# A change to a kernel

A Trainium2 kernel in raw Bass. Each change is traced through the code before it is run; then its result is given, and at the end why.

## The inputs

From the reference program:

~~~python
D_MODEL = 1024
BATCH = 1
SEQ = 512
DEPTH = 1
HEAD_DIM = 64
A_HEADS = 8
A_KV_HEADS = 2
A_WINDOW = 128
B_HEADS = 8
B_KV_GROUPS = 2
CMP_BLOCK = 32
CMP_STRIDE = 16
CMP_HIDDEN = 256
SLC_BLOCK = 64
SLC_TOPK = 16
NSA_WINDOW = 512
NUM_BUCKETS = 32
MAX_DISTANCE = 128
D_FF = 2816
CONV_WIDTH = 3
Q_BLOCK = 128
EPS = 1e-6
NEG = -1e30
BIG = 1e30
A_Q_DIM = A_HEADS * HEAD_DIM
A_KV_DIM = A_KV_HEADS * HEAD_DIM
B_Q_DIM = B_HEADS * HEAD_DIM
B_KV_DIM = B_KV_GROUPS * HEAD_DIM
B_GATE_DIM = 3 * B_HEADS
IN_SPLITS = (A_Q_DIM, A_KV_DIM, A_KV_DIM, B_Q_DIM, B_KV_DIM, B_KV_DIM, B_KV_DIM, B_KV_DIM, B_KV_DIM, B_KV_DIM, B_GATE_DIM, D_MODEL, D_MODEL)
IN_DIM = sum(IN_SPLITS)
IN_OFFSETS = tuple(int(o) for o in np.cumsum(IN_SPLITS)[:-1])
MEM_TOKENS = 256
ROPE_THETA = 10000.0
RMS_EPS = 1e-6
NEG_INF = -1e30
MLA_HEADS = 8
Q_LORA = 256
KV_LORA = 128
MLA_NOPE = 64
MLA_ROPE = 32
MLA_QK = MLA_NOPE + MLA_ROPE
MLA_V = 64
MLA_W = MLA_HEADS * MLA_V
DIFF_HEADS = 4
DIFF_D = 32
def setup_inputs(seed=0):
    out = dict(first_inputs(seed))
    for name, value in second_inputs(seed + 1).items():
        if name != "x":
            out[name + "_2"] = value
    return out
def setup_inputs(seed=0):
    import zlib
    import numpy as np
    out = dict(_drawn_inputs(seed))
    spreads = {}
    factors = {'norm_mix': 8.0,
     'attn_sinks': 8.0,
     'cmp_pos_k': 8.0,
     'norm_ffn': 3.42,
     'conv_b': 6.588,
     'norm_g_2': 8.0,
     'mla_q_norm_g_2': 8.0,
     'mla_kv_norm_g_2': 8.0,
     'mla_qn_g_2': 8.0,
     'mla_kn_g_2': 8.0,
     'diff_qn_g_2': 8.0,
     'diff_kn_g_2': 8.0,
     'diff_lambda_2': 3.683,
     'diff_subln_g_2': 8.0,
     'mem_norm_g_2': 8.0,
     'mem_qn_g_2': 8.0,
     'mem_kn_g_2': 8.0}
    for name, (base, spread) in spreads.items():
        noise = np.random.default_rng([zlib.crc32(name.encode()), seed]).standard_normal(out[name].shape)
        drawn = base * np.exp(spread * noise) if base else spread * noise
        out[name] = __import__('jax').numpy.asarray(drawn.astype(out[name].dtype))
    for name, factor in factors.items():
        out[name] = (out[name] * factor).astype(out[name].dtype)
    return out
~~~

## The kernel

This version passes the check below. Parts that the changes do not touch are left out, as marked.

~~~python
import math
import numpy as np
import concourse.bass as bass
from concourse import mybir
F = mybir.dt.float32
R = mybir.dt.float32r
I32 = mybir.dt.int32
ALU = mybir.AluOpType
ACT = mybir.ActivationFunctionType
AX = mybir.AxisListType
P = 128
SEQ = 512
# ... lines 13 to 15 left out
DH = 64
# ... lines 17 to 37 left out
UNIT = {}
NU = 0
for _n, _c in _PLAN:
    UNIT[_n] = NU
# ... lines 42 to 68 left out
class Chain:
    def __init__(self, eng, sem):
        self.eng, self.sem, self.n = eng, sem, 0
    def link(self, ins):
        self.n += 1
        ins.then_inc(self.sem, 1)
        self.eng.wait_ge(self.sem, self.n)
def build(nc, t, out):
    from contextlib import ExitStack
    ctx = ExitStack()
    with ctx:
        def sb(name, shape, dt=F):
            return ctx.enter_context(nc.sbuf_tensor(name, shape, dt))
        def sem(name):
            return ctx.enter_context(nc.semaphore(name))
# ... lines 84 to 87 left out
        with nc.sbuf_tensor("FX", [P, 8, SEQ], F) as FX:
# ... lines 89 to 99 left out
        RAW = sb("RAW", [P, 2, 1024])
        WHI = sb("WHI", [P, 2, 1024], R)
# ... lines 102 to 120 left out
        PS = ctx.enter_context(nc.psum_tensor("PS", [P, 8, SEQ], F))
# ... lines 122 to 132 left out
        def hi(tile):
            return BHI[:, tile, :] if tile < 24 else HHI[:, tile - 24, :] if tile < 32 else XR[:, 2 * (tile - 32), :]
        def lo(tile):
            return BLO[:, tile, :] if tile < 24 else HLO[:, tile - 24, :] if tile < 32 else XR[:, 2 * (tile - 32) + 1, :]
        def part(w, tile):
            return (hi, lo)[w](tile)
# ... lines 139 to 149 left out
        ld_x = [sem(f"ld_x{j}") for j in range(4)]
        ld_cols, ld_small, ld_mem, ld_bias = sem("ld_cols"), sem("ld_small"), sem("ld_mem"), [sem("ld_bias0"), sem("ld_bias1")]
        ld_oh, ld_tbl, ld_cmp, st_rows, ld_w2 = sem("ld_oh"), sem("ld_tbl"), sem("ld_cmp"), sem("st_rows"), sem("ld_w2")
        raw_loaded = [sem("raw_loaded0"), sem("raw_loaded1")]
        split_hi, split_lo, unit_used = sem("split_hi"), sem("split_lo"), sem("unit_used")
        consts, dve_step, act_step = sem("consts"), sem("dve_step"), sem("act_step")
        n_sq, n_acc, n_tot, n_rin, n_rstd, n_hi, n_lo, scaled = [sem("norm_" + s) for s in
            ("sq", "acc", "tot", "rin", "rstd", "hi", "lo", "scaled")]
        SCALED = dict(proj=0, merge=11, ffn=19, z=19 + 2 * NF)
        ga_done, ga_sig, ua_half, ua_done, ld_xr = [sem(s) for s in ("ga_done", "ga_sig", "ua_half", "ua_done", "ld_xr")]
        spread, mem_sq = sem("spread"), sem("mem_sq")
        mem_hi, mem_lo, mem_acc, mem_rows, mem_tot, mem_rin, mem_rstd = [sem("mem_" + s) for s in
            ("hi", "lo", "acc", "rows", "tot", "rin", "rstd")]
        r_fin, r_out, r_in = sem("r_fin"), sem("r_out"), sem("r_in")
        mla_sq = sem("mla_sq")
        oh_mm, oh_ev, tbl_ready = sem("oh_mm"), sem("oh_ev"), sem("tbl_ready")
        ang_ready = sem("ang_ready")
        sin_ready = sem("sin_ready")
# ... lines 168 to 173 stand in the diff
        gelu_done, gelu_t, gelu_copied, cmp_mm, cmp_hi, cmp_lo = [sem(s) for s in
            ("gelu_done", "gelu_t", "gelu_copied", "cmp_mm", "cmp_hi", "cmp_lo")]
        merge_act, merge_dve = sem("merge_act"), sem("merge_dve")
        x1_done, x2_done = sem("x1_done"), sem("x2_done")
        ffn_act, ffn_dve = sem("ffn_act"), sem("ffn_dve")
        h_tok, h_sq, h_v, h_rin, h_rs, h_nrm, h_tr, h_hi, h_lo = [sem("head_" + s) for s in
            ("tok", "sq", "v", "rin", "rs", "nrm", "tr", "hi", "lo")]
        z_done, lam_sum, lam_exp, vm_hi = [sem(s) for s in ("z_done", "lam_sum", "lam_exp", "vm_hi")]
        y_out, stored = sem("y_out"), sem("stored")
        stacked = [sem(f"stacked{h}") for h in range(4)]
        paired = [sem(f"paired{h}") for h in range(4)]
        diag = sem("diag")
        x_fin, x_out, x_in, m_tok = sem("x_fin"), sem("x_out"), sem("x_in"), sem("m_tok")
        ATT = {g: {s: sem(f"{g}_{s}") for s in
                   ("scores", "biased", "exped", "normed", "turned", "p_hi", "p_lo", "pv", "y_f", "y_hi", "y_lo")}
               for g in ("ab", "late")}
        dm_sq, dm_tot, dm_rin, dm_rstd, dm_spread, dm_read, dm_y, dm_hi, dm_lo, k_mm = [sem(s) for s in
            ("dm_sq", "dm_tot", "dm_rin", "dm_rstd", "dm_spread", "dm_read", "dm_y", "dm_hi", "dm_lo", "k_mm")]
        LATE_ORDER = [("mla", 0), ("mla", 1), ("diff", 0), ("mla", 2), ("mla", 3), ("diff", 1), ("mla", 4), ("diff", 2),
                      ("mla", 5), ("diff", 3), ("mla", 6), ("mem", 0), ("mem", 1), ("mem", 2), ("mem", 3), ("mla", 7)]
        CAUSAL = dict(spans=[(0, 128), (0, 256), (0, 384), (0, 512)], place=[(0, 0), (2, 0), (0, 128), (1, 0)],
# ... lines 195 to 199 left out
        MEMORY = dict(spans=[(0, 256)] * 4, place=[(0, 0), (0, 256), (1, 0), (1, 256)], groups=[[0, 1], [2, 3]])
        V_AT = 11
        PT_AB = (14, 18)
        KC = 0
# ... lines 204 to 221 left out
        for y, (blk, r, g) in enumerate(heads):
            rows = slice(g * DH, g * DH + DH)
# ... lines 224 to 234 left out
        DQ, DK, DV, MQ, MK, MV, Y_DM, Y_MEM, PT_DM, CQ, CKV = 20, 8, 10, 12, 22, 23, 20, 12, (0, 1280), (16, 15), 14
# ... lines 236 to 239 left out
        for h in range(4):
            for m in range(2):
                dv = whole(DV, 2).rearrange("p (t n) -> p t n", t=NT)
                dm.append(dict(kind="bias", h=h, stack=STACK[h][2 * m:2 * m + 2],
# ... lines 244 to 246 left out
                               bank=6 + h % 2, first=m == 1, last=m == 1, mode=("hold", "sub")[m], diff=True, **CAUSAL))
        for h in range(4):
            rows = slice(64 * (h % 2), 64 * (h % 2) + 64)
            mv = whole(MV).rearrange("p (t n) -> p t n", t=2)
            dm.append(dict(kind="bias", b0=[0, 0, 0, 0], h=h, pair=(lo(24 + h), lo(28 + h)),
                           v=lambda kb, h=h, mv=mv: mv[:, kb, (h // 2) * P:(h // 2 + 1) * P],
                           nkb=2, kb=lambda kb: (0, SEQ), scale=64 ** -0.5, y=4 + h, rows=rows,
                           ytile=Y_MEM + h // 2, ztile=6 + h // 2, bank=6 + h % 2, first=True, last=True, **MEMORY))
        mla = []
        for h in range(NH):
            mla.append(dict(kind="bias", q=[part(w, LQ + h)[0:96] for w in (0, 1)],
# ... lines 258 to 260 left out
                            y=h, rows=slice(64 * (h % 2), 64 * (h % 2) + 64), ytile=LQ + h // 2, ztile=h // 2,
                            bank=6 + h % 2, first=True, last=True, latent=True, **CAUSAL))
        LATE = [m for n, h in LATE_ORDER for m in (dm[2 * h:2 * h + 2] if n == "diff" else dm[8 + h:9 + h] if n == "mem" else [mla[h]])]
        for n, m in enumerate([m for m in LATE if m["last"]]):
            m["y"], m["bank"] = n, 6 + n % 2
        for maps in (ab, LATE):
            n = ng = nt = 0
            s_bank, t_bank = {}, {}
            for i, m in enumerate(maps):
                m["g0"], m["t0"] = ng, nt
                m["s_free"], m["t_free"] = [], []
                for g, qs in enumerate(m["groups"]):
                    b = m["place"][qs[0]][0]
                    m["s_free"].append(s_bank.get(b))
                    ng += 1
                    s_bank[b] = ("biased", ng)
                    if m.get("mode") != "hold":
                        m["t_free"].append(t_bank.get(b))
# ... lines 279 to 281 left out
                m["n0"] = m["t0"] - max(0, i - 8) if maps is ab else m["t0"] - len([n for n in maps[:i] if "latent" in n or "pair" in n])
                m["i"], m["prev"] = i, maps[i - 1]
                m["slot"] = i % 3 if maps is LATE else (i + 2) % 3 if i >= 9 else i % 2
                m["held"] = [n for n in maps[:i] if n["slot"] == m["slot"]][-1:]
                m["prev2"] = max([n["t1"] for n in maps[:i] if n["slot"] == m["slot"]], default=0)
                if m.get("mode") != "hold":
                    n += 1
# ... lines 289 to 294 stand in the diff
                    at += nk
        for m in LATE:
            m["pack"] = True
        GROUP = {"ab": (ab, PT_AB), "late": (LATE, PT_DM)}
        def diff_tile(maps, i):
            if 0 <= i < len(maps) and maps[i].get("diff") and maps[i]["last"] and maps[i]["h"] % 2:
                return maps[i]["h"] // 2
            return None
        LAST_THIRD = max(m["i"] for m in LATE if m["slot"] == 2)
        DIFF_AT = [m["i"] for m in LATE if m.get("diff") and m["last"] and m["h"] % 2]
        DIFF_BANK = [LATE[DIFF_AT[0]]["bank"], 5]
        def prob(m):
            if m["slot"] == 2 and "latent" not in m and "diff" not in m and "pair" not in m:
# ... lines 308 to 337 left out
        def late(g, tiles, kpart, bank, tb):
# ... lines 339 to 406 left out
        def _(sp):
# ... lines 408 to 410 left out
            sp.dma_start(RAW[:, 1, :], t["wstream"][1]).then_inc(raw_loaded[1], 16)
            sp.dma_start(RW[:, :], bass.AP(t["rows"].tensor, 0, [[0, P], [1, NROW]])).then_inc(ld_small, 16)
            sp.dma_start(POS[:, :], t["pos"]).then_inc(ld_small, 16)
            w = t["wstream"]
            for c in range(2, UNIT["wout"] + 1):
# ... lines 416 to 435 left out
                sp.dma_start(dst, src).then_inc(raw_loaded[c % 2], 16)
            def stream_pairs(first, last, back):
                with sp.Fori(first, last) as i:
                    for s in range(2):
                        sp.wait_ge(split_lo, 2 * i + (s - 1))
                        sp.dma_start(RAW[:, s, :], t["wstream"][2 * i + (s - back)]).then_inc(raw_loaded[s], 16)
            def stream_one(c, at):
                sp.wait_ge(split_lo, c - 1)
                sp.dma_start(RAW[:, c % 2, :], w[at]).then_inc(raw_loaded[c % 2], 16)
# ... lines 445 to 450 left out
            def stack_heads():
                sp.wait_ge(h_lo, 4)
                sp.wait_ge(unit_used, UNIT["wout2"] - 1)
                for h in range(4):
                    if h == 3:
                        sp.wait_ge(unit_used, UNIT["wout2"])
                        sp.wait_ge(ATT["late"]["scores"], mla[2]["g1"])
                    for m in range(2):
                        f = 64 * (h % 2) + 32 * m
                        rows = slice(f, f + 32)
                        for at in range(4):
                            to = slice(32 * at, 32 * at + 32)
                            sp.dma_start(STACK[h][2 * m][to, :].bitcast(F), part(at % 2, DQ + h // 2)[rows, :].bitcast(F)).then_inc(stacked[h], 16)
                            sp.dma_start(STACK[h][2 * m + 1][to, :].bitcast(F), part(at // 2, DK + h // 2)[rows, :].bitcast(F)).then_inc(stacked[h], 16)
            def pair_heads():
                sp.wait_ge(h_lo, 8)
                sp.wait_ge(ATT["late"]["scores"], dm[3]["g1"])
                for h in range(4):
                    rows = slice(64 * (h % 2), 64 * (h % 2) + 64)
                    for w in range(2):
                        to = slice(64 * w, 64 * w + 64)
                        sp.dma_start(lo(24 + h)[to, :].bitcast(F), part(w, MQ + h // 2)[rows, :].bitcast(F)).then_inc(paired[h], 16)
                        for half in (slice(0, 64), slice(64, 128)):
                            sp.dma_start(lo(28 + h)[half, 256 * w:256 * w + 256].bitcast(F),
                                         part(w, MK)[rows, 256 * (h // 2):256 * (h // 2) + 256].bitcast(F)).then_inc(paired[h], 16)
            for c in range(UNIT["tail"] // 2 * 2, NPOS):
# ... lines 477 to 481 left out
                sp.dma_start(RAW[:, c % 2, :], w[at]).then_inc(raw_loaded[c % 2], 16)
# ... lines 483 to 486 left out
        def _(pool):
# ... lines 488 to 502 left out
            def low_half(i, s):
                pool.wait_ge(split_hi, 2 * i + (s + 1))
                pool.tensor_tensor(WLO[:, s, :], RAW[:, s, :], WHI[:, s, :].bitcast(F), ALU.subtract).then_inc(split_lo, 1)
            def low_halves(first, last):
                if first % 2:
                    low_half(first // 2, 1)
                if (first + 1) // 2 < last // 2:
                    with pool.Fori((first + 1) // 2, last // 2) as i:
                        for s in range(2):
                            low_half(i, s)
                if last % 2 and last - 1 >= first + first % 2:
                    low_half(last // 2, 0)
            def widest(name, m, done):
# ... lines 516 to 521 stand in the diff
                if ahead > at:
                    low_halves(at, ahead)
                    at = ahead
# ... lines 525 to 532 stand in the diff
                    pool.wait_ge(first_sums, m["h"] + 1)
                    for q in range(NT):
                        ap = prob_of(m, q)
                        ins = pool.tensor_scalar(ap, ap, stat(m, WT)[:, q:q + 1], None, ALU.mult)
                    ins.then_inc(first_held, 1)
                elif "pair" in m:
                    pool.wait_ge(ATT["late"]["normed"], m["n0"] + 1)
                    for q in m["groups"][1]:
# ... lines 541 to 546 stand in the diff
            chain = Chain(act, act_step)
            def stream(c, n=0, i=0):
                if isinstance(c, int) and n == 0 and c >= NPOS:
                    return
                act.wait_ge(raw_loaded[c % 2], 16 * (c // 2 + 1) + 8 * n * i)
                if c >= 2 or n:
                    act.wait_ge(unit_used, (c - 1) + n * i)
                act.activation(WHI[:, c % 2, :], RAW[:, c % 2, :], ACT.Copy).then_inc(split_hi, 1)
            def used(c, n=0, i=0):
                act.wait_ge(unit_used, (c + 1) + n * i)
            def norm_tile(k, i, s, done=None):
# ... lines 558 to 561 left out
                if done is not None:
                    act.wait_ge(done, 2 * i + (s + 1))
                x = tile_at(X, i, s)
                act.activation(tile_at(HHI, i, s), x, ACT.Copy, scale=gain_at(NORM_GAIN[k], i, s)).then_inc(n_hi, 1)
# ... lines 566 to 577 left out
            for kt in range(KT):
                if kt % 2 == 0:
                    act.wait_ge(ld_x[kt // 2], 16)
                act.activation(HHI[:, kt, :], X[:, kt, :], ACT.Copy, scale=col("g_mix", kt)).then_inc(n_hi, 1)
# ... lines 582 to 601 left out
            for c in range(13):
                if c != 1:
                    stream(u + (c + 3 if c else 4))
                if c < 11:
                    act.wait_ge(scaled, c + 1)
                    ps = PS[:, c % 4, :]
                    if c < 8:
                        act.activation(hi(c)[0:64, :], ps[0:64, :], ACT.Copy)
                        act.activation(lo(c)[64:128, :], ps[64:128, :], ACT.Copy).then_inc(proj_hi, 1)
# ... lines 611 to 636 left out
            def blocks_high(w):
                act.wait_ge(cb_built, w + 1)
                act.activation(cat(0, CB[w], 4), PB[:, 0:2048], ACT.Copy).then_inc(cb_hi, 1)
# ... lines 640 to 644 left out
            for tk in range(NT):
                act.activation(vh[:, tk, :], PS[:, 4 + tk, 0:384], ACT.Copy, scale=RT[:, tk:tk + 1]).then_inc(v_hi, 1)
# ... lines 647 to 664 left out
            def attention(name):
                maps, pts = GROUP[name]
                A = ATT[name]
                for i in range(-1, len(maps) + (3 if name == "late" else 2)):
# ... lines 669 to 690 left out
                    if name == "ab" and i == LAST_CMP + 2:
                        act.wait_ge(gelu_t, 1)
                        act.activation(FX[:, 7, :], PS[:, 2, :], ACT.Copy).then_inc(gelu_copied, 1)
# ... lines 694 to 706 left out
                    if i + 1 < len(maps):
# ... lines 708 to 722 left out
                        if name == "late" and i == LAST_THIRD + 1:
                            act.wait_ge(A["turned"], maps[LAST_THIRD]["t1"])
                            act.dma_start(X[:, 4:8, :], x_keep[:, 4:8, :]).then_inc(x_in, 16)
                        if name == "late" and i == DIFF_AT[1] + 5:
# ... lines 727 to 736 left out
                    if name == "ab" and UA_FILL.get(i - 1, 0) % 2:
# ... lines 738 to 740 left out
                    if tile is not None:
                        act.wait_ge(dm_y, tile + 1)
                        act.activation(hi(Y_DM + tile), YT, ACT.Copy).then_inc(dm_hi, 1)
                    if 0 <= i - 2 < len(maps) and maps[i - 2]["last"]:
                        m = maps[i - 2]
                        rows, yt = m["rows"], hi(m["ytile"])
                        act.wait_ge(A["pv"], m["n"])
                        if name == "ab":
                            act.activation(yt[rows, :], PS[rows, m["bank"], :], ACT.Copy).then_inc(A["y_hi"], 1)
                        elif m.get("diff"):
                            if m["h"] == 2:
# ... lines 752 to 762 stand in the diff
                s = j % 2
                for e in range(2):
                    act.wait_ge(scaled, SCALED["merge"] + 2 * j + e + 1)
                    act.activation(FX[:, 2 * e + s, :], PS[:, 4 * s + e, :], ACT.Sigmoid).then_inc(merge_act, 1)
# ... lines 767 to 772 left out
                for e in range(2):
                    act.wait_ge(merge_dve, 6 * j + 3 + e)
                    act.activation(hi(14 + 2 * j + e), FX[:, 4 + 2 * e + s, :], ACT.Copy).then_inc(merge_act, 1)
                    act.dma_start(X[:, 2 * j + e, :], t["xT"][:, 2 * j + e, :]).then_inc(ld_xr, 16)
            def stream_and_norm(name, per, k, done, i):
                for s in range(2):
                    for e in range(per):
                        stream(UNIT[name] + per * s + e + 2, 2 * per, i)
                    norm_tile(k, i, s, done)
# ... lines 782 to 787 left out
            def ffn(i):
                for s in range(2):
                    pair = 2 * i + s
# ... lines 791 to 805 left out
                    act.activation(dst, FX[:, 6 + s, :], ACT.Copy).then_inc(ffn_act, 1)
# ... lines 807 to 829 left out
            def head_square(k):
# ... lines 831 to 836 left out
                if "v" in h:
# ... lines 838 to 840 left out
                    act.activation(v, src, ACT.Copy).then_inc(h_v, 1)
# ... lines 842 to 883 left out
            act.activation(GATE[:, 0, 0:2], PS[:, 5, 10:12], ACT.Copy).then_inc(mem_rstd, 1)
# ... lines 885 to 913 left out
            act.activation(FX[:, 7, :], PS[:, 7, :], ACT.Copy).then_inc(r_fin, 1)
            act.activation(RSTD, PS[:, 6, :], ACT.Copy).then_inc(n_rstd, 1)
# ... lines 916 to 965 left out
            stream(UNIT["tail"] + 24)
            head_hi(7)
            for z in range(8):
                act.wait_ge(scaled, SCALED["z"] + 1 + ZS.index(f"z{z}"))
                act.activation(FX[:, z, :], FX[:, z, :], ACT.Silu).then_inc(z_done, 1)
# ... lines 971 to 978 stand in the diff
                for s in range(2):
                    stream(u + 2 + s, 2, i)
            for n in range(KT):
                act.wait_ge(y_out, n + 1)
# ... lines 983 to 985 left out
        def _(dve):
            chain = Chain(dve, dve_step)
            link = chain.link
            def norm_tile(k, i, s):
                dve.wait_ge(n_hi, 2 * i + (8 * k + s + 1))
                dve.scalar_tensor_tensor(out=tile_at(HLO, i, s), in0=tile_at(X, i, s), scalar=gain_at(NORM_GAIN[k], i, s),
                                         in1=tile_at(HHI, i, s).bitcast(F), op0=ALU.mult, op1=ALU.subtract).then_inc(n_lo, 1)
# ... lines 993 to 1002 left out
            def scale(bank):
                dve.tensor_tensor(PS[:, bank, :], PS[:, bank, :], RSTD, ALU.mult).then_inc(scaled, 1)
# ... lines 1005 to 1008 left out
            def weight_low(c):
                if c >= 2:
                    dve.wait_ge(split_lo, c)
                dve.wait_ge(split_hi, c + 1)
                dve.tensor_tensor(WLO[:, c % 2, :], RAW[:, c % 2, :], WHI[:, c % 2, :].bitcast(F), ALU.subtract).then_inc(split_lo, 1)
            weight_low(0)
            dve.wait_ge(ld_cols, 16)
            for kt in range(KT):
                dve.wait_ge(n_hi, kt + 1)
                dve.scalar_tensor_tensor(out=HLO[:, kt, :], in0=X[:, kt, :], scalar=col("g_mix", kt),
                                         in1=HHI[:, kt, :].bitcast(F), op0=ALU.mult, op1=ALU.subtract).then_inc(n_lo, 1)
# ... lines 1020 to 1034 left out
            def low_from_psum(dst_lo, dst_hi, src):
                return dve.tensor_tensor(dst_lo, src, dst_hi.bitcast(F), ALU.subtract)
            for c in range(11):
                dve.wait_ge(unit_used, UNIT["proj"] + c + 1)
                scale(c % 4)
                dve.wait_ge(proj_hi, c + 1)
                ps = PS[:, c % 4, :]
                if c < 8:
                    low_from_psum(hi(c)[64:128, :], hi(c)[0:64, :], ps[0:64, :])
                    low_from_psum(lo(c)[0:64, :], lo(c)[64:128, :], ps[64:128, :]).then_inc(proj_out, 1)
                else:
                    for g in range(2 if c == 8 else 1):
                        rows = slice(64 * g, 64 * g + 64)
# ... lines 1048 to 1051 left out
            for c in (11, 12):
                dve.wait_ge(unit_used, UNIT["proj"] + c + 1)
# ... lines 1054 to 1058 left out
            def blocks(w):
                for g in range(2):
                    rows = slice(64 * g, 64 * g + 64)
# ... lines 1062 to 1068 left out
            def blocks_low(w):
                dve.wait_ge(cb_hi, w + 1)
                dve.tensor_tensor(cat(1, CB[w], 4), PB[:, 0:2048], cat(0, CB[w], 4).bitcast(F),
                                  ALU.subtract).then_inc(cb_lo, 1)
            def gate_a(n, c):
                dve.wait_ge(unit_used, c + 1)
# ... lines 1075 to 1080 left out
            for tk in range(NT):
                dve.wait_ge(v_hi, NT + 1)
                dve.scalar_tensor_tensor(out=vl[:, tk, :], in0=PS[:, 4 + tk, 0:384], scalar=RT[:, tk:tk + 1],
                                         in1=vh[:, tk, :].bitcast(F), op0=ALU.mult, op1=ALU.subtract).then_inc(v_lo, 1)
# ... lines 1085 to 1110 left out
            def normed(A, m):
# ... lines 1112 to 1130 left out
                if m.get("mode") == "sub":
                    dve.wait_ge(first_held, m["h"] + 1)
                for qs in m["groups"][:2] if "ks" in m or "latent" in m else m["groups"][:1] if "pair" in m else m["groups"]:
                    for q in qs:
# ... lines 1135 to 1141 left out
                        if m.get("mode") == "sub":
# ... lines 1143 to 1147 left out
            def attention(name):
                maps, pts = GROUP[name]
                A = ATT[name]
                for i in range(-1, len(maps) + (2 if name == "ab" else 3)):
# ... lines 1152 to 1155 left out
                    if name == "ab" and i == LAST_CMP + 3:
                        dve.wait_ge(cmp_hi, 1)
                        for g in range(2):
                            rows, kc = slice(64 * g, 64 * g + 64), slice(KC + 32 * g, KC + 32 * g + 32)
                            for half in (slice(0, 64), slice(64, 128)):
                                low_from_psum(lo(22)[half, kc], hi(22)[rows, kc], PS[rows, 2, 64 * g:64 * g + 32])
# ... lines 1162 to 1164 left out
                    tile = diff_tile(maps, i - 4)
                    if tile is not None:
                        dve.wait_ge(dm_spread, tile + 1)
                        dve.scalar_tensor_tensor(out=YT, in0=YT, scalar=col("subln"), in1=PS[:, DIFF_BANK[tile], :],
                                                 op0=ALU.mult, op1=ALU.mult).then_inc(dm_read, 1)
# ... lines 1170 to 1180 stand in the diff
                        for g, qs in enumerate(m["groups"]):
                            dve.wait_ge(A["p_hi"], m["t0"] + g + 1)
                            for q in [q for q in qs if q < 4]:
                                for (to_lo, src), (to_hi, _) in zip(turned_aps(m, pt, q, 1), turned_aps(m, pt, q, 0)):
                                    ins = low_from_psum(to_lo, to_hi, src)
# ... lines 1186 to 1190 left out
                    if name == "ab" and i == LATE_K:
                        for ktile in (9, 10):
                            dve.wait_ge(late_hi, ktile - 8)
                            raw = key_raw(ktile)
                            rows = slice(64 * (ktile - 9), 64 * (ktile - 9) + 64)
                            for half in (slice(0, 64), slice(64, 128)):
                                ins = dve.tensor_tensor(lo(K_AT[ktile][1])[half, :], raw, hi(K_AT[ktile][1])[rows, :].bitcast(F),
                                                        ALU.subtract)
                            ins.then_inc(late_lo, 1)
                    if name == "ab" and i - 1 in UA_FILL:
                        n = UA_FILL[i - 1]
                        if n % 2:
                            dve.wait_ge(unit_used, UNIT["ua"] + n // 2 + 1)
# ... lines 1204 to 1208 left out
                    if tile is not None:
                        dve.wait_ge(dm_hi, tile + 1)
                        low_from_psum(lo(Y_DM + tile), hi(Y_DM + tile), YT).then_inc(dm_lo, 1)
                    if 0 <= i - 2 < len(maps) and maps[i - 2]["last"]:
                        m = maps[i - 2]
                        rows, yh, yl = m["rows"], hi(m["ytile"]), lo(m["ytile"])
                        ps = PS[rows, m["bank"], :]
                        if name == "ab":
                            dve.wait_ge(A["y_hi"], m["y"] + 1)
# ... lines 1218 to 1224 stand in the diff
                        link(dve.tensor_scalar(SS[:, 0:8], PS[:, DIFF_BANK[tile], 0:8], 1.0 / 64, EPS, ALU.mult, ALU.add))
                        dve.reciprocal(SS[:, 0:8], SS[:, 0:8]).then_inc(dm_rin, 1)
            attention("ab")
            def rope_angles():
                link(dve.tensor_copy(KR[:, :, 0], POS[:, :]))
# ... lines 1230 to 1235 left out
                for n, dst, shift in ((1, COS, 0.25), (2, SIN, 0.0)):
                    turns, r = KR[:, :, 16:32], dst[:, :, 16:32]
                    link(dve.tensor_scalar(turns, ang, 1.0 / (2 * math.pi), shift, ALU.mult, ALU.add))
                    link(dve.tensor_scalar(turns, turns, magic, magic, ALU.add, ALU.subtract))
# ... lines 1240 to 1246 left out
            for j in range(4):
                s = j % 2
                for e in range(2):
                    dve.wait_ge(unit_used, UNIT["merge"] + 3 * j + e + 1)
# ... lines 1251 to 1257 left out
                dve.wait_ge(unit_used, UNIT["merge"] + 3 * j + 3)
# ... lines 1259 to 1267 left out
                for e in range(2):
                    dve.wait_ge(merge_act, 4 * j + 3 + e)
                    n = 14 + 2 * j + e
                    low_from_psum(lo(n), hi(n), FX[:, 4 + 2 * e + s, :]).then_inc(merge_dve, 1)
            def residual(name, per, done, k=None):
                def one(i):
                    for s in range(2):
                        dve.wait_ge(unit_used, UNIT[name] + 2 * per * i + per * (s + 1))
                        x = tile_at(X, i, s)
                        dve.tensor_tensor(x, PS[:, s, :], x, ALU.add).then_inc(done, 1)
# ... lines 1278 to 1289 left out
            def ffn(i):
                for s in range(2):
                    d = 12 * i + 6 * s
                    for e in range(2):
                        dve.wait_ge(unit_used, 4 * i + (UNIT["ffn"] + 2 * s + e + 1))
# ... lines 1295 to 1314 left out
                    low_from_psum(l_, h_, FX[:, 6 + s, :]).then_inc(ffn_dve, 1)
# ... lines 1316 to 1325 left out
            def down_add(i, s):
                base = UNIT["down"] + 6 * i if i < 2 else UNIT["down2"] + 6 * (i - 2)
                dve.wait_ge(unit_used, base + 3 * (s + 1))
# ... lines 1329 to 1556 left out
        def _(pe):
# ... lines 1558 to 1618 left out
            def gate_a(n):
                if n >= 2:
                    pe.wait_ge(ga_done, max(2, n))
                unit_T(gc_unit("ga", n), GA_BANK[n], H).then_inc(unit_used, 1)
            def compress(n):
# ... lines 1624 to 1631 left out
                ins.then_inc(unit_used, 1)
# ... lines 1633 to 1694 left out
            def turn(A, m):
                pr = prob(m)
                for g, qs in enumerate(m["groups"]):
                    if "ks" in m and g == 2:
                        pe.wait_ge(wide, m["i"] - 7)
                    elif "pair" in m and g == 1:
                        pe.wait_ge(mem_half, m["h"] + 1)
                    elif "latent" in m and g == 2:
                        pe.wait_ge(wide_last, 1 + len([n for n in LATE[:m["i"]] if "latent" in n]))
# ... lines 1704 to 1707 left out
                    elif "bias" in m:
                        pe.wait_ge(ga_done, 1 if m.get("sink") else 8)
# ... lines 1710 to 1719 left out
            def values(name, A, m, pts):
                pe.wait_ge(A["p_lo" if name == "ab" else "p_hi"], m["t1"])
                y = m["y"]
                if m["first"] and y >= 2:
                    if name == "ab":
                        pe.wait_ge(A["y_lo"], y - 1)
# ... lines 1726 to 1736 stand in the diff
                for kb in range(m["nkb"]):
                    q0, q1 = m["kb"](kb)
                    if name == "late":
                        ins = pe.matmul(PS[:, m["bank"], q0:q1], m["v"](kb), turned_block(m, pt, kb, 0), start=m["first"] and kb == 0,
                                        stop=m["last"] and kb == m["nkb"] - 1, skip_group_check=True)
                        continue
                    ins = three(PS[:, m["bank"], q0:q1], [m["v"][w](kb) for w in (0, 1)],
                                [turned_block(m, pt, kb, w) for w in (0, 1)],
                                m["first"] and kb == 0, m["last"] and kb == m["nkb"] - 1, skip_group_check=True)
                for q in range(NT if "cmp" in m else 0):
                    ins = pe.matmul(PS[:, m["bank"], q * P:(q + 1) * P], v_cmp(q), turned_cmp(m),
                                    start=False, stop=False, skip_group_check=True)
                ins.then_inc(A["pv"], 1)
            def attention(name):
                maps, pts = GROUP[name]
                A = ATT[name]
                for i in range(-2, len(maps) + 2):
                    if name == "late" and i == 0:
                        pe.wait_ge(vm_hi, 4)
                        pe.wait_ge(h_lo, 8)
                    if name == "late" and i == 1:
                        pe.wait_ge(z_done, 8)
                    if name == "late" and i == DIFF_AT[1] + 5:
# ... lines 1760 to 1796 left out
            def gate_b(j, e):
                unit_T(UNIT["merge"] + 3 * j + e, 4 * (j % 2) + e, H).then_inc(unit_used, 1)
            def up_a(A, i):
                if i in UA_FILL:
# ... lines 1801 to 1804 left out
                    else:
                        pe.wait_ge(A["y_lo"], 8 + n)
                    half = 4 * (n % 2)
                    unit_T(c, ua_bank(n), lambda j: (hi(j - half), lo(j - half)),
                           subs=range(half, half + 4)).then_inc(unit_used if n % 2 else ua_half, 1)
# ... lines 1810 to 1814 left out
            for j in range(4):
# ... lines 1816 to 1820 left out
                else:
                    pe.wait_ge(ATT["ab"]["y_lo"], 16)
# ... lines 1823 to 1825 left out
                unit_T(c, 4 * (j % 2) + 3, yb, subs=range(4, 8)).then_inc(unit_used, 1)
            def dense(name, acts, done, order, tile_ready):
                c0 = UNIT[name]
                unit_T(c0, 0, acts, subs=order, tile_ready=tile_ready).then_inc(unit_used, 1)
                unit_T(c0 + 1, 1, acts).then_inc(unit_used, 1)
                with pe.Fori(1, 4) as i:
                    for s in range(2):
                        pe.wait_ge(done, 2 * i + (s - 1))
                        unit_T(c0 + s, s, acts, 2, i).then_inc(unit_used, 1)
# ... lines 1835 to 1862 left out
            def down(i, s):
# ... lines 1864 to 1866 left out
                for e in range(3):
                    if (i, s, e) == (0, 0, 2):
                        pe.wait_ge(ffn_dve, 6 * NF)
                    unit_T(base + 3 * s + e, s, lambda j, e=e: (hi(8 * e + j), lo(8 * e + j)), 0, 0,
                           range(min(8, NF - 8 * e)), e == 0, e == 2).then_inc(unit_used, 1)
# ... lines 1872 to 1892 left out
            def key_part(k, name):
# ... lines 1894 to 1898 left out
                ins.then_inc(unit_used, 1)
            def value_part():
# ... lines 1901 to 1905 left out
                ins.then_inc(unit_used, 1)
# ... lines 1907 to 1944 left out
            unit_T(tail("z7"), 0, H).then_inc(unit_used, 1)
            head_turn(4)
            pe.wait_ge(*tok_at(5, 2))
            unit_T(tail("z0"), 1, H).then_inc(unit_used, 1)
            pe.wait_ge(h_lo, 5)
            unit_T(tail("z1"), 6, H).then_inc(unit_used, 1)
            head_turn(5)
            pe.wait_ge(h_lo, 5)
            unit_T(tail("z2"), 7, H).then_inc(unit_used, 1)
# ... lines 1954 to 1959 left out
            unit_T(tail("z4"), 1, H).then_inc(unit_used, 1)
            pe.wait_ge(scaled, SCALED["z"] + 1)
            unit_T(tail("z3"), 0, H).then_inc(unit_used, 1)
            pe.wait_ge(*tok_at(7, 4))
            unit_T(tail("z6"), 3, H).then_inc(unit_used, 1)
            head_turn(7)
            pe.wait_ge(scaled, SCALED["z"] + 6)
            unit_T(tail("z5"), 0, H).then_inc(unit_used, 1)
# ... lines 1968 to 1972 left out
            attention("late")
            A = ATT["late"]
            pe.wait_ge(dm_lo, 2)
            YO = [Y_DM, Y_DM + 1, Y_MEM, Y_MEM + 1]
            yo = lambda j: (hi(LQ + j), lo(LQ + j)) if j < 4 else (hi(YO[j - 4]), lo(YO[j - 4]))
# ... lines 1978 to 1984 stand in the diff
    d = np.maximum(dist, 1).astype(np.float32)
    large = 16 + (np.log(d / np.float32(16)) / np.float32(math.log(8.0)) * np.float32(16)).astype(np.int32)
    return np.where(dist < 16, dist, np.minimum(large, NBUCKET - 1))
def _onehot():
# ... lines 1989 to 1997 left out
def kernel(**inputs):
# ... lines 1999 to 2014 left out
    def pair(m, axis):
# ... lines 2016 to 2032 left out
    stream = np.concatenate([
        tiles(np.concatenate([pair(qa, 1), pair(qb, 1), ka, ksl, kw, kc, vc], axis=1)),
        pad(rows2(np.concatenate([va, vsl, vw, gn], axis=1), 408)), w1, merge, tiles(a["w_out"][0]), wf, down,
        pad(rows2(a["w_mem_kv_2"][0], 512)),
        pad(rows2(v[:, 0:416], 416)), pad(rows2(v[:, 416:928], 512)), pad(rows2(v[:, 928:1440], 512)),
        tiles(v[:, 1440:2464]), pad(uq), ukv, tiles(a["w_out_2"][0])])
# ... lines 2039 to 2049 left out
    rows = np.concatenate([a["mla_qn_g_2"][0], a["mla_kn_g_2"][0], a["diff_qn_g_2"][0], a["diff_kn_g_2"][0],
# ... lines 2051 to 2067 left out
~~~

## The check

Each version is built for the chip and then run in the instruction-level simulator with its race detector on. The run must end, and the outputs must be finite and agree with the reference within bounds. A version can fail by a data race, a semaphore race, a deadlock, NaN or inf, wrong values, a read of memory that it has not written, or a refusal by the build. The simulator fills memory that was never written with NaN and refuses most reads of bytes that still belong to an earlier tile.

## Change 1, to the kernel above

~~~diff
--- before.py
+++ after.py
@@ -168,6 +168,7 @@
         proj_hi, proj_out = sem("proj_hi"), sem("proj_out")
         wide, wide_last = sem("wide"), sem("wide_last")
         first_sums, first_held, mem_half = sem("first_sums"), sem("first_held"), sem("mem_half")
+        yp_hi, yl_hi, yl_lo, yd = sem("yp_hi"), sem("yl_hi"), sem("yl_lo"), sem("yd")
         late_hi, late_lo = sem("late_hi"), sem("late_lo")
         v_hi, v_lo = sem("v_hi"), sem("v_lo")
         cb_built, cb_hi, cb_lo = sem("cb_built"), sem("cb_hi"), sem("cb_lo")
@@ -289,6 +290,7 @@
                 m["n"] = n
                 if maps is LATE and not m.get("diff"):
                     m["yf"] = 1 + len([n for n in maps[:i] if "yf" in n])
+                    m["apart"] = i + 1 < len(maps)
                 at, m["p"] = 0, []
                 for k0, nk in m["spans"]:
                     m["p"].append(at)
@@ -516,6 +518,18 @@
                 pool.wait_ge(ATT[name]["normed"], m["n0"] + 1)
                 ap = prob_of(m, 3)
                 pool.tensor_scalar(ap, ap, stat(m, WT)[:, 3:4], None, ALU.mult).then_inc(done, 1)
+            def tile_parts(m, done):
+                if not m.get("apart"):
+                    return
+                pool.wait_ge(wide_last, len([n for n in LATE[:done] if "latent" in n]))
+                pool.wait_ge(mem_half, len([n for n in LATE[:done] if "pair" in n]))
+                pool.wait_ge(first_held, len([n for n in LATE[:done] if n.get("mode") == "hold"]))
+                pool.wait_ge(ATT["late"]["y_f"], m["yf"])
+                rows, y = m["rows"], FX[m["rows"], m["ztile"], :]
+                pool.tensor_copy(hi(m["ytile"])[rows, :], y).then_inc(yp_hi, 1)
+                pool.wait_ge(yp_hi, m["yf"])
+                pool.tensor_tensor(lo(m["ytile"])[rows, :], y, hi(m["ytile"])[rows, :].bitcast(F), ALU.subtract).then_inc(ATT["late"]["y_lo"], 1)
+                pool.wait_ge(ATT["late"]["y_lo"], m["yf"])
             at = 2
             for i in range(8, len(ab)):
                 ahead = UNIT["ua"] + 2 + len([n for n in UA_FILL if n + 1 < i and UA_FILL[n] % 2])
@@ -525,8 +539,14 @@
                 widest("ab", ab[i], wide)
             low_halves(at, UNIT["mem"])
             pool.wait_ge(split_lo, UNIT["down2"] + 1)
-            low_halves(UNIT["down2"] + 1, UNIT["wout2"] + 2)
+            low_halves(UNIT["down2"] + 1, UNIT["wout2"])
             for m in LATE:
+                if m["i"] == 2:
+                    for c in (UNIT["wout2"], UNIT["wout2"] + 1):
+                        pool.wait_ge(raw_loaded[c % 2], 16 * (c // 2 + 1))
+                        pool.wait_ge(unit_used, c - 1)
+                        pool.tensor_copy(WHI[:, c % 2, :], RAW[:, c % 2, :]).then_inc(split_hi, 1)
+                    low_halves(UNIT["wout2"], UNIT["wout2"] + 2)
                 if "latent" in m:
                     widest("late", m, wide_last)
                 elif m.get("mode") == "hold":
@@ -541,6 +561,9 @@
                         ap = prob_of(m, q)
                         ins = pool.tensor_scalar(ap, ap, stat(m, WT)[:, q:q + 1], None, ALU.mult)
                     ins.then_inc(mem_half, 1)
+                if m["i"] >= 2:
+                    tile_parts(LATE[m["i"] - 2], m["i"] + 1)
+            tile_parts(LATE[-2], len(LATE))
             low_halves(UNIT["wout2"] + 2, NPOS)
         @block.scalar
         def _(act):
@@ -752,11 +775,11 @@
                                 act.wait_ge(dm_lo, 1)
                             act.activation(YT[rows, :], PS[rows, m["bank"], :], ACT.Copy).then_inc(A["y_hi"], 1)
                             if m["h"] % 2:
-                                act.wait_ge(A["y_hi"], m["y"] + 1)
+                                act.wait_ge(A["y_hi"], m["h"] + 1)
                                 act.activation(YSQ, YT, ACT.Square).then_inc(dm_sq, 1)
-                        else:
-                            act.wait_ge(A["y_f"], m["yf"])
-                            act.activation(yt[rows, :], PS[rows, m["bank"], :], ACT.Copy).then_inc(A["y_hi"], 1)
+                        elif not m["apart"]:
+                            act.wait_ge(yd, 1)
+                            act.activation(yt[rows, :], PS[rows, m["bank"], :], ACT.Copy).then_inc(yl_hi, 1)
             attention("ab")
             u = UNIT["merge"]
             for j in range(4):
@@ -971,8 +994,6 @@
             used(tail("ukv"))
             for tk in range(NT):
                 act.activation(whole(LV[tk]), PS[:, (4, 5, 6, 7)[tk], :], ACT.Copy).then_inc(vm_hi, 1)
-            stream(UNIT["tail"] + 25)
-            stream(UNIT["wout2"] + 1)
             attention("late")
             u = UNIT["wout2"]
             with act.Fori(0, 3) as i:
@@ -1170,11 +1191,11 @@
                         dve.wait_ge(dm_read, tile + 1)
                         dve.scalar_tensor_tensor(out=YT, in0=YT, scalar=1.0 - LAM_INIT, in1=FX[:, 4 + tile, :],
                                                  op0=ALU.mult, op1=ALU.mult).then_inc(dm_y, 1)
-                    if 0 <= i - 3 < len(maps) and "yf" in maps[i - 3]:
+                    if 0 <= i - 3 < len(maps) and "yf" in maps[i - 3] and not maps[i - 3]["apart"]:
                         m = maps[i - 3]
                         rows = m["rows"]
-                        dve.wait_ge(A["y_hi"], m["y"] + 1)
-                        low_from_psum(lo(m["ytile"])[rows, :], hi(m["ytile"])[rows, :], PS[rows, m["bank"], :]).then_inc(A["y_lo"], 1)
+                        dve.wait_ge(yl_hi, 1)
+                        low_from_psum(lo(m["ytile"])[rows, :], hi(m["ytile"])[rows, :], PS[rows, m["bank"], :]).then_inc(yl_lo, 1)
                     if name == "ab" and 0 <= i - 1 < len(maps):
                         m = maps[i - 1]
                         pt = turned_slot(name, m)
@@ -1218,7 +1239,11 @@
                             low_from_psum(yl[rows, :], yh[rows, :], ps).then_inc(A["y_lo"], 1)
                         elif not m.get("diff"):
                             dve.wait_ge(A["pv"], m["n"])
-                            dve.tensor_tensor(ps, ps, FX[rows, m["ztile"], :], ALU.mult).then_inc(A["y_f"], 1)
+                            z = FX[rows, m["ztile"], :]
+                            if m["apart"]:
+                                dve.tensor_tensor(z, ps, z, ALU.mult).then_inc(A["y_f"], 1)
+                            else:
+                                dve.tensor_tensor(ps, ps, z, ALU.mult).then_inc(yd, 1)
                     if diff_tile(maps, i - 3) is not None:
                         tile = diff_tile(maps, i - 3)
                         dve.wait_ge(dm_tot, tile + 1)
@@ -1726,11 +1751,11 @@
                     else:
                         before = [n for n in LATE if n["last"]][y - 2]
                         if not before.get("diff"):
-                            pe.wait_ge(A["y_lo"], before["yf"])
+                            pe.wait_ge(A["y_f"], before["yf"])
                         elif before["h"] % 2 and m["bank"] == DIFF_BANK[before["h"] // 2]:
                             pe.wait_ge(dm_read, before["h"] // 2 + 1)
                         else:
-                            pe.wait_ge(A["y_hi"], y - 1)
+                            pe.wait_ge(A["y_hi"], before["h"] + 1)
                 if m["first"] and name == "ab" and y > 8:
                     pe.wait_ge(ua_done, y - 8)
                 pt = turned_slot(name, m)
@@ -1978,7 +2003,7 @@
             dense("wout2", yo, y_out, [4, 5, 6, 7, 0, 1, 2, 3],
                   {4: (A["biased"], LATE[-1]["g1"]), 6: (A["y_lo"], max(dm[8]["yf"], dm[9]["yf"])),
                    7: (A["y_lo"], max(dm[10]["yf"], dm[11]["yf"])), 0: (A["y_lo"], max(m["yf"] for m in mla[:4])),
-                   2: (A["y_lo"], mla[5]["yf"]), 3: (A["y_lo"], mla[7]["yf"])})
+                   2: (A["y_lo"], mla[5]["yf"]), 3: (yl_lo, 1)})
     return nc
 def _t5_bucket(dist):
     dist = np.maximum(dist, 0)
~~~

### Trace

1. Hunks in order.
- New semaphores `yp_hi, yl_hi, yl_lo, yd`.
- `m["apart"]` on late non-diff maps.
- New Pool helper `tile_parts`, which reads FX and writes hi/lo of `ytile`.
- Pool builds WHI for units wout2 and wout2+1 at late map 2. `low_halves` now stops at wout2 first.
- Calls of `tile_parts` inside and after the LATE loop.
- ACT waits on late `y_hi` by `m["h"]+1`, and copies only the last map, under `yd`/`yl_hi`.
- ACT drops two `stream` calls.
- DVE drops the low part except for the last map, and writes the gated product into FX (`z`) instead of PSUM.
- PE waits `y_f` or `y_hi` by head for bank reuse.
- `dense` gates tile 3 on `yl_lo`.

2. Map numbering. LATE expands to 20 maps: 0 mla0, 1 mla1, 2/3 diff0, 4 mla2, 5 mla3, 6/7 diff1, 8 mla4, 9/10 diff2, 11 mla5, 12/13 diff3, 14 mla6, 15-18 mem0-3, 19 mla7. The `yf` values are mla0..5 = 1..6, mla6 = 7, mem0..3 = 8..11, mla7 = 12. `apart` is false only for mla7. The y order gives diff0 y=2, diff1 y=5, diff2 y=7, diff3 y=9.

3. Does Pool cover every apart map once? In the loop, map i calls `tile_parts(LATE[i-2], i+1)` for i=2..19, which covers maps 0..17. The call after the loop covers `LATE[-2]`, map 18. Diff maps return through `m.get("apart")`. `y_f` is incremented by DVE in order 1..11, and Pool waits `m["yf"]` in the same order. Both `yp_hi` and late `y_lo` reach 11. The counts agree.

4. Are the three leading waits in `tile_parts` satisfiable? At i=2, done=3: latent maps among 0..2 give 2, pairs 0, holds 1. Pool issued `wide_last` twice and `first_held` once just before. At i=19, latent 8, pairs 4, holds 4, all issued already. They wait only on Pool's own earlier instructions.

5. Can Pool's wait on `y_f` stall others in a ring? After map i, Pool waits for map i-2's product. DVE makes it in its iteration i, after `pv` of i-2. PE's turn of maps up to i needs only Pool work already issued. DVE's `first_held` wait for a sub map i+1 needs hold map i, which Pool also handled before this wait. The order of turn and values inside PE's loop is left out. Counting only the non-hold maps, late has two PT slots (`PT_DM = (0, 1280)`), so evacuating map i needs values(i-2) done, and a turn of i+1 placed ahead of values(i-2) looks impossible in the passing code. No ring is visible.

6. Semaphore ordering of the new WHI work. Removed ACT calls: `stream(UNIT["tail"] + 25)`, `stream(UNIT["wout2"] + 1)`; the first follows `stream(tail+24)`, so it is wout2. ACT waited `raw_loaded` at 16*(c//2+1) and `unit_used` at c-1, and Pool repeats both. Is `split_hi` now raised by two engines unordered? Pool's `low_halves(..., wout2)` waited `split_hi >= wout2`, so ACT's last increment has landed. ACT's next is for wout2+2, after `unit_used >= wout2+1`, which needs PE to consume Pool's unit. The increments are ordered.

7. Do the raw loads arrive? The load of wout2+1 waits `split_lo` at c-1 = wout2, which is reached by the shortened `low_halves`. The load of wout2 needs less. `unit_used >= wout2` was met before ACT's late attention in the old code, so it does not depend on late maps. `low_halves(wout2, wout2+2)` for even wout2 is one Fori trip of two slots. For odd it is one half with s=1, no Fori, then one half with s=0. Two increments come out either way, and `low_half` waits `split_hi` for the copy just issued.

8. Does postponing `split_lo` for wout2 and wout2+1 block SP before `stack_heads`? The place of that call is left out. It cannot precede the load of wout2+1, because head 3 waits for late map 4's scores, and ACT's old stream of wout2+1 stood before late attention. If it stands directly behind the load of wout2+1, nothing is delayed. If it stood later, SP would wait for Pool through maps 0 and 1, whose scores need no stack, but diff0's scores would sit behind. Whether DVE reaches `normed` of map 1 first is not printed. This remains a small risk.

9. Ordering of FX. DVE computes `z = ps * z` in place at rows `m["rows"]`, one tensor input from PSUM and one from SBUF, which is legal. ACT's Silu writes precede it: PE waits `z_done, 8` at i==1 and DVE waits `pv`, provided values(0) is not earlier. The passing read needed the same ordering, and the write happens in the same instruction. Heads sharing a `ztile` use other rows, and diff reads FX tiles 4 and 5 while mla uses 0..3 and mem 6, 7. Pool reads after `y_f`. No overlap.

10. Targets of Pool's writes. mla y goes to LQ+h//2, whose q reader (head h//2) issued scores before this pv. mem y goes to tiles 12 and 13, whose rows were copied by `pair_heads` before the scores of the same head. All operands are SBUF; GpSimd never touches PSUM here, which the Trainium skill's PSUM page forbids. Copy and subtract keep the same rows, so each core handles its own partitions, and `yp_hi` is awaited between them anyway.

11. Bank reuse by PE. For a non-diff predecessor only DVE reads the bank now, and `y_f` fires on that read's completion. For diff predecessors `y_hi` rises only for diff heads: y=4 waits 1; y=7 waits `dm_read` (bank 7 is DIFF_BANK[0]); y=9 waits 3; y=11 waits 4 (bank 7 is not 5). ACT's `y_hi >= h+1` for h=1 and 3 equals 2 and 4. No PSUM conflict arises.

12. Last map. DVE at i=21 multiplies in PSUM and raises `yd`. ACT at i=21 copies and raises `yl_hi`. DVE at i=22 waits 1, subtracts and raises `yl_lo`. Both loops run to 22. PE tile order is 4,5,6,7,0,...: tile 6 waits 9, tile 7 waits 11, tile 0 waits 4, tile 2 waits 6, and tile 3 waits `yl_lo`. mla6's half (yf 7) is already covered by the wait for 11. `y_lo` implies hi, since Pool waited `yp_hi`.

13. Leftovers. Late waits on the old `y_hi`, `y_f` or `y_lo` totals inside omitted lines (1760-1796, 727-736) cannot be checked; the printed ones that needed it were all adjusted. The semaphore names in the printed lines come to roughly 160. Pool's WHI rounding into float32r feeds a matching subtraction, so hi+lo still holds the value.

14. Weighing. No certain fault was met. The riskiest new access is Pool's read of the gated FX tile, closed by `pool.wait_ge(ATT["late"]["y_f"], m["yf"])`. The remaining doubt is a deadlock through SP's hidden order or a hidden stale count. The forecast is a pass.

Verdict before the run: it passes the check (chance of passing: 84 in 100).

### Result

The version passed the check. It also gave the right result on a Trainium2 chip.

## Why change 1 passed

A near version failed with a data race:

~~~text
RaceCondition: Serialization hazard (Pool instruction with Q7 core 0 reading SBUF partitions 64-79 then Pool instruction with Q7 core 4 reading SBUF partitions 64-79): the earlier instruction is Pool instruction #206 and engine Pool is only synchronized with Pool instructions through #205 when the current instruction issues; two Q7 cores both reading, or both writing, the same 16 SBUF partitions at the same time can corrupt data and hang the Pool engine (seen on trn2 hardware). Make the Pool engine wait for the earlier instruction's completion before it issues the current one.
Earlier instruction:
[cut]
~~~

From that version to this one:

~~~diff
--- before.py
+++ after.py
@@ -519,7 +519,10 @@
                 ap = prob_of(m, 3)
                 pool.tensor_scalar(ap, ap, stat(m, WT)[:, 3:4], None, ALU.mult).then_inc(done, 1)
-            def tile_parts(m):
+            def tile_parts(m, done):
                 if not m.get("apart"):
                     return
+                pool.wait_ge(wide_last, len([n for n in LATE[:done] if "latent" in n]))
+                pool.wait_ge(mem_half, len([n for n in LATE[:done] if "pair" in n]))
+                pool.wait_ge(first_held, len([n for n in LATE[:done] if n.get("mode") == "hold"]))
                 pool.wait_ge(ATT["late"]["y_f"], m["yf"])
                 rows, y = m["rows"], FX[m["rows"], m["ztile"], :]
@@ -527,4 +530,5 @@
                 pool.wait_ge(yp_hi, m["yf"])
                 pool.tensor_tensor(lo(m["ytile"])[rows, :], y, hi(m["ytile"])[rows, :].bitcast(F), ALU.subtract).then_inc(ATT["late"]["y_lo"], 1)
+                pool.wait_ge(ATT["late"]["y_lo"], m["yf"])
             at = 2
             for i in range(8, len(ab)):
@@ -559,6 +563,6 @@
                     ins.then_inc(mem_half, 1)
                 if m["i"] >= 2:
-                    tile_parts(LATE[m["i"] - 2])
-            tile_parts(LATE[-2])
+                    tile_parts(LATE[m["i"] - 2], m["i"] + 1)
+            tile_parts(LATE[-2], len(LATE))
             low_halves(UNIT["wout2"] + 2, NPOS)
         @block.scalar
~~~

The easiest place to break was on Pool itself. `tile_parts` works on `m["rows"]`, which starts at partition 64 for odd heads. Cores are counted from the operand's start (settled), so core 0 takes partitions 64-79 there. In a full-tile `low_half` or `widest` multiply, core 4 takes them. The message gives the rule: two Q7 cores must not both read, or both write, the same 16 partitions at once. The GPSIMD page adds that program order on Pool does not hold the cores together.

The closing `pool.wait_ge(ATT["late"]["y_lo"], m["yf"])` makes Pool wait for the subtraction before any full-tile instruction. The near version lacked it. Its message has core 0 on 64-79 first, then core 4, with Pool synchronized only through #205. So #206 is likely the `tensor_tensor` of an odd head and #205 the `tensor_copy` that `yp_hi` covers. The later one is likely the next `widest("late", m, wide_last)`, whose `normed` wait says nothing of #206.

The three added leading waits, on `wide_last`, `mem_half` and `first_held`, order the opposite direction: full-tile multiplies before a half-tile copy. No run isolates them (not run).

The trace in hindsight. The pass was forecast, but the deciding hazard was missed. Step 4 treated the leading waits only as a deadlock risk, and no step asked what they or the trailing `y_lo` wait protect.

Step 10's "each core handles its own partitions" holds only for the copy against the subtract, which start at the same partition: with rows from 64, core 0 serves 64-79, which core 4 serves in a full-tile instruction. The `yp_hi` wait does not cover the copy against the neighbour before it, or the subtract against the neighbour after it.

Step 13's "roughly 160" is wrong: the semaphores in the printed lines count to 143.

Steps 5, 8 and 13 rested partly on left-out lines. The result settles their doubts for this version: no ring, no blocked SP, no fatal stale count. Steps 9, 11 and 12 recount correctly.

To carry over. When work on a partition range starting at 64 is added to Pool beside full-tile Pool instructions, check for a completion wait both before and after it, because different Q7 cores serve the same partitions in the two forms.
